# A change to a kernel

A Trainium2 kernel in raw Bass. Each change is traced through the code before it is run; then its result is given, and at the end why.

## The inputs

From the reference program:

~~~python
D_MODEL = 1024
BATCH = 1
SEQ = 256
DEPTH = 2
D_RNN = D_MODEL
RG_HEADS = 4
RG_BLOCK = D_RNN // RG_HEADS
RG_CONV_WIDTH = 4
RG_C = 8.0
D_CONV = D_MODEL
CONV_KERNEL = 31
D_FF = D_MODEL * 7 // 2
N_EXPERTS = 8
TOP_K = 2
D_FF_EXPERT = D_MODEL * 7 // 2
RMS_EPS = 1e-6
LN_EPS = 1e-5
kernel_name = "hybrid_rglru_conformer_moe_trunk"
_drawn_inputs = setup_inputs
def setup_inputs(seed: int = 0) -> dict:
    key = jax.random.key(seed)
    ks = jax.random.split(key, 32)
    f32 = jnp.float32
    n_even = (DEPTH + 1) // 2
    n_odd = DEPTH // 2
    def nrm(k, shape, fan_in):
        return jax.random.normal(k, shape, f32) * (fan_in ** -0.5)
    def small(k, shape, scale=0.02):
        return jax.random.normal(k, shape, f32) * scale
    u = jax.random.uniform(ks[11], (n_even, D_RNN), f32, minval=0.9, maxval=0.999)
    rec_lambda = jnp.log(u) - jnp.log1p(-u)
    return {
        "x": jax.random.normal(ks[0], (BATCH, SEQ, D_MODEL), f32),
        "norm_mix": 1.0 + small(ks[1], (DEPTH, D_MODEL)),
        "norm_ffn": 1.0 + small(ks[2], (DEPTH, D_MODEL)),
        "norm_out": 1.0 + small(ks[3], (D_MODEL,)),
        "rec_w_in": nrm(ks[4], (n_even, D_MODEL, 2 * D_RNN), D_MODEL),
        "rec_conv_w": nrm(ks[5], (n_even, RG_CONV_WIDTH, D_RNN), RG_CONV_WIDTH),
        "rec_conv_b": small(ks[6], (n_even, D_RNN)),
        "rec_gate_a_w": nrm(ks[7], (n_even, RG_HEADS, RG_BLOCK, RG_BLOCK), RG_BLOCK),
        "rec_gate_a_b": small(ks[8], (n_even, RG_HEADS, RG_BLOCK)),
        "rec_gate_x_w": nrm(ks[9], (n_even, RG_HEADS, RG_BLOCK, RG_BLOCK), RG_BLOCK),
        "rec_gate_x_b": small(ks[10], (n_even, RG_HEADS, RG_BLOCK)),
        "rec_lambda": rec_lambda,
        "rec_w_out": nrm(ks[12], (n_even, D_RNN, D_MODEL), D_RNN),
        "ffn_w_gate_up": nrm(ks[13], (n_even, D_MODEL, 2 * D_FF), D_MODEL),
        "ffn_w_down": nrm(ks[14], (n_even, D_FF, D_MODEL), D_FF),
        "cnv_w_pw1": nrm(ks[15], (n_odd, D_MODEL, 2 * D_CONV), D_MODEL),
        "cnv_b_pw1": small(ks[16], (n_odd, 2 * D_CONV)),
        "cnv_dw_w": nrm(ks[17], (n_odd, CONV_KERNEL, D_CONV), CONV_KERNEL),
        "cnv_dw_b": small(ks[18], (n_odd, D_CONV)),
        "cnv_ln_g": 1.0 + small(ks[19], (n_odd, D_CONV)),
        "cnv_ln_b": small(ks[20], (n_odd, D_CONV)),
        "cnv_w_pw2": nrm(ks[21], (n_odd, D_CONV, D_MODEL), D_CONV),
        "cnv_b_pw2": small(ks[22], (n_odd, D_MODEL)),
        "moe_router": nrm(ks[23], (n_odd, D_MODEL, N_EXPERTS), D_MODEL),
        "moe_w_gate_up": nrm(ks[24], (n_odd, N_EXPERTS, D_MODEL, 2 * D_FF_EXPERT), D_MODEL),
        "moe_w_down": nrm(ks[25], (n_odd, N_EXPERTS, D_FF_EXPERT, D_MODEL), D_FF_EXPERT),
    }
def setup_inputs(seed=0):
    import zlib
    import numpy as np
    out = dict(_drawn_inputs(seed))
    spreads = {}
    factors = {'norm_out': 27.07,
     'rec_gate_a_b': 8.0,
     'rec_gate_x_b': 8.0,
     'cnv_ln_b': 2.967,
     'cnv_b_pw1': 3.46,
     'cnv_dw_b': 2.718,
     'cnv_ln_g': 2.818}
    for name, (base, spread) in spreads.items():
        noise = np.random.default_rng([zlib.crc32(name.encode()), seed]).standard_normal(out[name].shape)
        drawn = base * np.exp(spread * noise) if base else spread * noise
        out[name] = __import__('jax').numpy.asarray(drawn.astype(out[name].dtype))
    for name, factor in factors.items():
        out[name] = (out[name] * factor).astype(out[name].dtype)
    return out
~~~

## The kernel

This version passes the check below. Parts that the changes do not touch are left out, as marked.

~~~python
import concourse.bass as bass
from concourse import mybir
from contextlib import ExitStack
F32 = mybir.dt.float32
F32R = mybir.dt.float32r
I32 = mybir.dt.int32
ACT = mybir.ActivationFunctionType
ALU = mybir.AluOpType
AX = mybir.AxisListType
P = 128
D = 1024
SEQ = 256
TT = SEQ // P
KT = D // P
FF = D * 7 // 2
NC = 512
NB = FF // NC
HEADS = 4
NE = 8
# ... lines 20 to 23 left out
RAW = 6
PARTS = 3
UNIT = 2048
BLOCK_UNITS = 6
EXPERT_UNITS = NB * BLOCK_UNITS
V_MIX, V_FFN, V_CW, V_CB, V_GA, V_GX, V_LAM = 0, 2, 4, 8, 9, 10, 11
# ... lines 30 to 35 left out
U_FFN = 14
U_PW1 = U_FFN + EXPERT_UNITS
# ... lines 38 to 45 stand in the diff
        def sem(name):
            return ctx.enter_context(nc.semaphore(name))
# ... lines 48 to 52 left out
        res = sb("res", [P, TT, D])
# ... lines 54 to 62 left out
        with ExitStack() as s:
# ... lines 64 to 66 left out
            rtmp = sb("rtmp", [P, KT, SEQ], F32, s)
# ... lines 68 to 72 left out
            rg = sb("rg", [P, KT, SEQ], F32, s)
            ig = sb("ig", [P, KT, SEQ], F32, s)
            root = sb("root", [P, KT, SEQ], F32, s)
            sp = sb("sp", [P, 8, KT], F32, s)
        with ExitStack() as s:
            normed_f = sb("normed_f", [P, TT, D], F32, s)
# ... lines 79 to 84 left out
            xs_hi = sb("xs_hi", [P, TT, D], F32R, s)
            xs_lo = sb("xs_lo", [P, TT, D], F32R, s)
            xe_hi = sb("xe_hi", [P, KT, P], F32R, s)
            xe_lo = sb("xe_lo", [P, KT, P], F32R, s)
            pick = sb("pick", [P, TT, P], F32R, s)
            place_e = sb("place_e", [P, TT, P], F32R, s)
            with ExitStack() as s2:
                routed_t = sb("routed_t", [P, 4, NC], F32, s2)
            ye_hi = sb("ye_hi", [P, D], F32R, s)
            ye_lo = sb("ye_lo", [P, D], F32R, s)
            zeros = sb("zeros", [P, NC], F32R, s)
            iota = sb("iota", [P, 2 * P], F32, s)
            earlier = sb("earlier", [P, NE, NE], F32, s)
            upper = sb("upper", [P, P], F32, s)
            ones = sb("ones", [P, P], F32, s)
# ... lines 100 to 103 left out
            chosen = sb("chosen", [P, TT, NE], F32, s)
            gate = sb("gate", [P, TT, NE], F32, s)
            slot = sb("slot", [P, TT, NE + 1], F32, s)
            small = sb("small", [P, 8], F32, s)
            most = sb("most", [P, 1], I32, s)
        with ExitStack() as s:
            normed_c = sb("normed_c", [P, TT, D], F32, s)
# ... lines 111 to 113 left out
            dw = sb("dw", [P, KT, SEQ], F32, s)
            sq = sb("sq", [P, KT, SEQ], F32, s)
# ... lines 116 to 124 left out
        ps = ctx.enter_context(nc.psum_tensor("ps", [P, 8, NC], F32))
        unit_landed = [sem(f"unit_landed{i}") for i in range(RAW)]
        hi_ready, lo_ready, units_used = sem("hi_ready"), sem("lo_ready"), sem("units_used")
# ... lines 128 to 134 left out
        dve_step = sem("dve_step")
# ... lines 136 to 139 left out
        y_out, r_out, i_out, gated = sem("y_out"), sem("r_out"), sem("i_out"), sem("gated")
        lam_exp, lam_ready, tau_ready, root_ready = sem("lam_exp"), sem("lam_ready"), sem("tau_ready"), sem("root_ready")
        decay_ready = sem("decay_ready")
        lam_neg = sem("lam_neg")
        z_ready, z_hi_r, z_lo_r = sem("z_ready"), sem("z_hi_r"), sem("z_lo_r")
        res_ready = sem("res_ready")
        f_sil, f_hid, f_t, f_hthi, f_htlo = (sem(n) for n in ("f_sil", "f_hid", "f_t", "f_hthi", "f_htlo"))
        c_sig, c_u = sem("c_sig"), sem("c_u")
        diag_ready, diag_used, dw_done = sem("diag_ready"), sem("diag_used"), sem("dw_done")
        mean_t, centred, sq_ready, var_t, lnv_ready, lnr_ready, ln_done, silu_c = (sem(n) for n in (
# ... lines 150 to 152 left out
        xs_ready, xs_hi_r, xs_lo_r, xr_t, xr_out = sem("xs_ready"), sem("xs_hi_r"), sem("xs_lo_r"), sem("xr_t"), sem("xr_out")
        router_landed, router_ready, logit_rows_r = sem("router_landed"), sem("router_ready"), sem("logit_rows_r")
        logits_t, ranked, counted, exp_l, pick_r, pick_t, place_r = (sem(n) for n in (
            "logits_t", "ranked", "counted", "exp_l", "pick_r", "pick_t", "place_r"))
        lmax_r, most_r = sem("lmax_r"), sem("most_r")
        gathered, xe_hi_r, xe_lo_r = sem("gathered"), sem("xe_hi_r"), sem("xe_lo_r")
        m_sil, m_hid, m_t, m_hthi, m_htlo = (sem(n) for n in (
            "m_sil", "m_hid", "m_t", "m_hthi", "m_htlo"))
        ye_hi_r, ye_lo_r, scattered, added = (sem(n) for n in (
# ... lines 162 to 168 left out
        def half(mat, kh, col):
            return tile4(mat[kh * NC:(kh + 1) * NC, col:col + NC])
        rec_units = ([half(A["rec_w_in"][0], kh, D + g * NC) for g in range(2) for kh in range(2)]
                     + [half(A["rec_w_in"][0], kh, 0) for kh in range(2)]
                     + [A[n][0].rearrange("h (k p) j -> p (h k) j", p=P) for n in ("rec_gate_a_w", "rec_gate_x_w")]
# ... lines 174 to 180 stand in the diff
        moe_gu = A["moe_w_gate_up"][0]
        moe_dn = A["moe_w_down"][0].rearrange("e f n -> (e f) n")
        @block.sync
        def _(sp_):
            sp_.dma_start(res[:, 0, :], A["x"][0][0:P, :]).then_inc(x_landed, 16)
            sp_.dma_start(res[:, 1, :], A["x"][0][P:SEQ, :]).then_inc(x_landed, 16)
            def load(base, src, rounds=0):
                slot_n = base % RAW
                if base >= RAW:
                    sp_.wait_ge(lo_ready, base - (RAW - 1) + RAW * rounds)
# ... lines 191 to 274 left out
        def _(act):
# ... lines 276 to 278 left out
            def link(ins):
                steps[0] += 1
                ins.then_inc(act_step, 1)
                act.wait_ge(act_step, steps[0])
            def split_hi(base, rounds=0):
                slot_n, part = base % RAW, base % PARTS
                act.wait_ge(unit_landed[slot_n], 16 * (base // RAW + 1) + 16 * rounds)
                if base >= PARTS:
                    act.wait_ge(units_used, base - (PARTS - 1) + RAW * rounds)
                nc.scalar.activation(w_hi[:, part, :], raw[:, slot_n, :], ACT.Copy).then_inc(hi_ready, 1)
# ... lines 289 to 293 left out
            def norm_square(n, keep):
                for c in range(2):
                    if n:
                        act.wait_ge(res_ready, 2 * (n - 1) + c + 1)
# ... lines 298 to 300 left out
            def norm_hi(n, vrow):
                act.wait_ge(colv_ready, 1)
                for k in range(KT):
                    act.wait_ge(norm_t, 4 * n + k // 2 + 1)
# ... lines 305 to 313 stand in the diff
            def x_evac(g):
                act.wait_ge(units_used, 2 * g + 2)
                b = 4 - 4 * g
                nc.scalar.activation(xpad[:, 4 * g:4 * g + 4, REC_TAPS - 1:], ps[:, b:b + 4, 0:SEQ], ACT.Copy).then_inc(x_out, 1)
            def xc_round(g):
                act.wait_ge(conv_done, g + 1)
                nc.scalar.activation(xc_hi[:, 4 * g:4 * g + 4, :], xc[:, 4 * g:4 * g + 4, :], ACT.Copy).then_inc(xc_hi_r, 1)
            def y_evac(g, used):
                act.wait_ge(units_used, used)
# ... lines 323 to 334 left out
            split_hi(7)
            y_evac(0, 6)
            split_hi(8)
# ... lines 338 to 358 stand in the diff
            split_hi(12)
            act.wait_ge(z_ready, 2)
# ... lines 361 to 369 stand in the diff
                    nc.scalar.activation(sil[:, t, :], ps[:, 2 * t, :], ACT.Silu, scale=rstd[:, t:t + 1]).then_inc(f_sil, 1)
            def round_hidden(j):
                for t in range(TT):
                    act.wait_ge(f_t, TT * j + t + 1)
                    nc.scalar.activation(ht_hi[:, t, :, :], ps[:, 2 * t + 1, :].rearrange("p (q n) -> p q n", q=4),
                                         ACT.Copy).then_inc(f_hthi, 1)
# ... lines 376 to 388 left out
            split_hi(U_PW1), split_hi(U_PW1 + 1)
            norm_square(2, normed_c)
            split_hi(U_PW1 + 2)
# ... lines 392 to 407 stand in the diff
                    n = k * PE_TAPS + i
                    if n >= 4:
# ... lines 410 to 421 stand in the diff
                    g = k // 4
                    s = slice(4 * g, 4 * g + 4)
                    act.wait_ge(silu_c, k + 1)
                    nc.scalar.activation(z_hi[:, s, :], act_c[:, s, :], ACT.Copy).then_inc(cz_hi, 1)
            split_hi(U_PW2 + 3)
            act.wait_ge(res_ready, 5)
            half_squares(0, normed_f)
            act.wait_ge(res_ready, 6)
            act.dma_start(grow[:, :], A["norm_ffn"][1:2, :].broadcast_to([P, D])).then_inc(late_landed, 16)
            half_squares(1, normed_f)
# ... lines 432 to 452 stand in the diff
                        act.wait_ge(m_hid, s0 + s)
                    nc.scalar.activation(sil[:, 0, :], ps[:, 0, :], ACT.Silu).then_inc(m_sil, 1)
                def round_hidden(s):
                    act.wait_ge(m_t, s0 + 1 + s)
                    nc.scalar.activation(ht_hi[:, 0, :, :].rearrange("p q n -> p (q n)"), ps[:, 2, :],
                                         ACT.Copy).then_inc(m_hthi, 1)
                def round_output(e, used):
                    act.wait_ge(units_used, used)
                    nc.scalar.activation(ye_hi[:, :], ps[:, 4:6, :].rearrange("p b n -> p (b n)"), ACT.Copy).then_inc(ye_hi_r, 1)
                def keep_place(e, scattered_before):
                    if scattered_before is not None:
                        act.wait_ge(scattered, scattered_before)
                    act.wait_ge(pick_t, e + 1 + p * (NE + 1))
                    nc.scalar.activation(place_e[:, :, :].rearrange("p t n -> p (t n)"), ps[:, 3, 0:TT * P],
                                         ACT.Copy).then_inc(place_r, 1)
# ... lines 468 to 486 left out
                keep_place(0, None)
                with act.Fori(2, NB) as j:
                    step(0, j)
                tokens_in(1)
# ... lines 491 to 504 stand in the diff
            with act.If(crowd > P):
                expert_pass(1, N_UNITS)
            act.wait_ge(moe_over, 1)
            act.dma_start(grow[:, :], A["norm_out"].rearrange("(o n) -> o n", o=1).broadcast_to([P, D])).then_inc(gout_landed, 16)
# ... lines 509 to 511 left out
        def _(dve):
            steps = [0]
            def link(ins):
                steps[0] += 1
                ins.then_inc(dve_step, 1)
                dve.wait_ge(dve_step, steps[0])
            def split_lo(base, rounds=0):
                slot_n, part = base % RAW, base % PARTS
                dve.wait_ge(hi_ready, base + 1 + RAW * rounds)
                nc.vector.tensor_tensor(w_lo[:, part, :], raw[:, slot_n, :], w_hi[:, part, :].bitcast(F32),
                                        ALU.subtract).then_inc(lo_ready, 1)
            def mean_square(n):
                dve.wait_ge(squares, 2 * TT * (n + 1))
                nc.vector.scalar_tensor_tensor(out=var[:], in0=ss[:, 0, :], scalar=RMS_EPS, in1=ss[:, 1, :],
                                               op0=ALU.add, op1=ALU.add).then_inc(var_ready, 1)
            def norm_scale(n, keep):
                mean_square(n)
                dve.wait_ge(rstd_ready, n + 1)
                for c in range(2):
                    s = slice(c * NC, (c + 1) * NC)
                    for t in range(TT):
                        ins = nc.vector.tensor_scalar(keep[:, t, s], res[:, t, s], rstd[:, t:t + 1], None, ALU.mult)
                    ins.then_inc(normed_ready, 1)
# ... lines 535 to 592 left out
            link(nc.vector.scalar_tensor_tensor(out=sp[:, 6, :], in0=acc, scalar=2.0, in1=sp[:, 5, :],
                                                op0=ALU.mult, op1=ALU.add))
            nc.vector.tensor_scalar(sp[:, 7, :], sp[:, 6, :], 4.0, None, ALU.mult)
            nc.vector.tensor_scalar(sp[:, 0, :], sp[:, 6, :], -8.0, None, ALU.mult).then_inc(lam_ready, 1)
            split_lo(9), split_lo(10)
# ... lines 598 to 616 stand in the diff
                    dve.wait_ge(units_used, used - 1 + c)
                    for t in range(TT):
                        s = slice(c * NC, (c + 1) * NC)
                        ins = nc.vector.tensor_tensor(res[:, t, s], res[:, t, s], ps[:, bank + 2 * t + c, :], ALU.add)
# ... lines 621 to 628 stand in the diff
            ins.then_inc(router_ready, 1)
            def hidden_block(j, up_done):
                dve.wait_ge(units_used, up_done)
                for t in range(TT):
                    dve.wait_ge(f_sil, TT * j + t + 1)
                    nc.vector.scalar_tensor_tensor(out=hid[:, t, :], in0=ps[:, 2 * t + 1, :], scalar=rstd[:, t:t + 1],
                                                   in1=sil[:, t, :], op0=ALU.mult, op1=ALU.mult).then_inc(f_hid, 1)
            def rest_hidden(j):
                for t in range(TT):
                    dve.wait_ge(f_hthi, TT * j + t + 1)
                    nc.vector.tensor_tensor(ht_lo[:, t, :, :].rearrange("p q n -> p (q n)"), ps[:, 2 * t + 1, :],
                                            ht_hi[:, t, :, :].bitcast(F32).rearrange("p q n -> p (q n)"),
                                            ALU.subtract).then_inc(f_htlo, 1)
            split_lo(U_FFN + 3)
            dve.wait_ge(rstd_ready, 2)
            with dve.Fori(1, NB) as j:
# ... lines 645 to 649 left out
                for k in range(3, 6):
                    split_lo(first + k, j)
            split_lo(U_PW1 - 2), split_lo(U_PW1 - 1)
            hidden_block(NB - 1, U_PW1 - 2)
# ... lines 654 to 666 stand in the diff
                    nc.vector.scalar_tensor_tensor(
                        out=upad[:, k, DW_TAPS - 1:], in0=ps[:, 4 + i, 0:SEQ],
                        scalar=colv[:, k, V_PW:V_PW + 1], in1=sig[:, i, :], op0=ALU.add, op1=ALU.mult).then_inc(c_u, 1)
# ... lines 670 to 680 left out
            def join_taps(g):
                for k in range(4 * g, 4 * g + 4):
                    dve.wait_ge(diag_used, (k + 1) * PE_TAPS)
                    nc.vector.tensor_tensor(dw[:, k, :], dw[:, k, :], ps[:, k % 4, 0:SEQ], ALU.add).then_inc(dw_done, 1)
# ... lines 685 to 702 left out
            for g in range(2):
                s = slice(4 * g, 4 * g + 4)
                nc.vector.tensor_tensor(dw[:, s, :], dw[:, s, :], ps[:, 4:5, 0:SEQ].broadcast_to([P, 4, SEQ]),
                                        ALU.subtract).then_inc(centred, 1)
            for g in range(2):
                dve.wait_ge(sq_ready, g + 1)
                nc.vector.tensor_reduce(sq_sum[:, g, :], sq[:, 4 * g:4 * g + 4, :].rearrange("p k n -> p n k"),
                                        AX.X, ALU.add).then_inc(sq_sum_ready, 1)
            dve.wait_ge(var_t, 1)
            nc.vector.tensor_scalar(ln_var[:], ps[:, 5, 0:TT], LN_EPS, None, ALU.add).then_inc(lnv_ready, 1)
            dve.wait_ge(lnr_ready, 1)
            for t in range(TT):
# ... lines 715 to 723 stand in the diff
                dve.wait_ge(cz_hi, g + 1)
                nc.vector.tensor_tensor(z_lo[:, s, :], act_c[:, s, :], z_hi[:, s, :].bitcast(F32), ALU.subtract).then_inc(cz_lo, 1)
            split_lo(U_PW2 + 3)
# ... lines 727 to 731 left out
            mean_square(3)
            dve.wait_ge(rstd_ready, 4)
            dve.wait_ge(late_landed, 32)
# ... lines 735 to 743 stand in the diff
                ins = nc.vector.tensor_scalar(logit[:, t, :], ps[:, 1, t * NE:(t + 1) * NE], rstd[:, t:t + 1], None, ALU.mult)
            link(ins)
            for t in range(TT):
                other = logit[:, t:t + 1, :].broadcast_to([P, NE, NE])
# ... lines 748 to 754 left out
            link(nc.vector.tensor_tensor(cmp_gt[:, :, :, :].rearrange("p t a b -> p (t a b)"),
                                         cmp_gt[:, :, :, :].rearrange("p t a b -> p (t a b)"),
                                         cmp_eq[:, :, :, :].rearrange("p t a b -> p (t a b)"), ALU.add))
            link(nc.vector.tensor_reduce(rank[:, :, :].rearrange("p t e -> p (t e)"),
                                         cmp_gt[:, :, :, :].rearrange("p t a b -> p (t a) b"), AX.X, ALU.add))
            nc.vector.tensor_scalar(chosen[:, :, :], rank[:, :, :], 1.5, None, ALU.is_lt).then_inc(ranked, 1)
# ... lines 761 to 782 stand in the diff
                    for t in range(TT):
                        ins = nc.vector.tensor_scalar(pick[:, t, :], iota[:, p * P:(p + 1) * P],
# ... lines 785 to 795 stand in the diff
                    nc.vector.tensor_tensor(hid[:, 0, :], sil[:, 0, :], ps[:, 1, :], ALU.mult).then_inc(m_hid, 1)
                def rest_hidden(s):
                    dve.wait_ge(m_hthi, s0 + 1 + s)
                    nc.vector.tensor_tensor(ht_lo[:, 0, :, :].rearrange("p q n -> p (q n)"), ps[:, 2, :],
# ... lines 800 to 812 stand in the diff
                    for k in (0, 1):
                        split_lo(first - 2 + k, s)
                    if output_of_last:
                        rest_output(e - 1)
# ... lines 817 to 821 left out
                    for k in (4, 5):
                        split_lo(first - 2 + k, s)
                    hidden(s, first + 2 + RAW * s)
# ... lines 825 to 830 stand in the diff
                split_lo(first + 3)
                hidden(0, first + 4)
# ... lines 833 to 839 left out
                with dve.Fori(1, NE) as e:
                    step(e, 0)
                    step(e, 1, output_of_last=True)
                    make_pick(e + 1)
                    with dve.Fori(2, NB) as j:
# ... lines 845 to 855 stand in the diff
            with dve.If(crowd > P):
                expert_pass(1, N_UNITS)
            nc.vector.memset(small[:, 7:8], 0.0).then_inc(moe_over, 1)
# ... lines 859 to 861 left out
            for t in range(TT):
                nc.vector.scalar_tensor_tensor(out=normed_f[:, t, :], in0=res[:, t, :], scalar=rstd[:, t:t + 1],
                                               in1=grow[:, :], op0=ALU.mult, op1=ALU.mult).then_inc(out_ready, 1)
        @block.tensor
        def _(pe):
# ... lines 867 to 880 left out
            def channel_major(u0, banks, xt, fresh=None):
                for kh in range(2):
                    if fresh is not None:
                        pe.wait_ge(xt_lo_ready, fresh + 4 * (kh + 1))
                    u = u0 + kh
                    pe.wait_ge(lo_ready, u + 1)
                    q = u % PARTS
                    for nt in range(4):
                        for k in range(4):
                            c = slice(k * NC + nt * P, k * NC + nt * P + P)
                            ins = passes(ps[:, banks + nt, 0:SEQ], (w_hi[:, q, c], w_lo[:, q, c]),
                                         (xt[0][:, 4 * kh + k, :], xt[1][:, 4 * kh + k, :]),
                                         start=(kh == 0 and k == 0), stop=(kh == 1 and k == 3))
                    ins.then_inc(units_used, 1)
# ... lines 895 to 914 left out
            xt = (xt_hi, xt_lo)
# ... lines 916 to 966 left out
            def ffn_down(j, base, rounds=0, first=False):
                for c in range(2):
# ... lines 969 to 975 left out
                    ins.then_inc(units_used, 1)
# ... lines 977 to 987 left out
            ffn_down(NB - 1, U_PW1 - 2)
# ... lines 989 to 999 stand in the diff
                pe.wait_ge(c_u, k + 1)
                if k >= 4:
                    pe.wait_ge(dw_done, k - 3)
                for i in range(PE_TAPS):
                    n = k * PE_TAPS + i
                    pe.wait_ge(diag_ready, n + 1)
                    nc.tensor.matmul(ps[:, k % 4, 0:SEQ], diag[:, n % 4, :], upad[:, k, i:i + SEQ],
                                     start=(i == 0), stop=(i == PE_TAPS - 1)).then_inc(diag_used, 1)
# ... lines 1008 to 1032 left out
            ins.then_inc(logits_t, 1)
            pe.wait_ge(ranked, 1)
# ... lines 1035 to 1049 stand in the diff
                            ins = project(ps[:, bank, :], (xe_hi[:, kk, :], xe_lo[:, kk, :]), q, k,
                                          start=(kk == 0), stop=(kk == KT - 1), loose=False)
                        ins.then_inc(units_used, 1)
# ... lines 1053 to 1055 left out
                def down(s, base, rounds=0):
                    pe.wait_ge(m_htlo, s0 + 1 + s)
                    for c in range(2):
# ... lines 1059 to 1062 left out
                        ins.then_inc(units_used, 1)
                def gather(n):
                    pe.wait_ge(pick_r, n + 1 + p * (NE + 1))
                    for k in range(KT):
                        dst = ps[:, 6 + k // 4, (k % 4) * P:(k % 4 + 1) * P]
                        for t in range(TT):
# ... lines 1069 to 1084 stand in the diff
                                         skip_group_check=True)
                def step(e, j, scatter_last=False):
                    s = NB * e + j
                    pe.wait_ge(m_sil, s0 + s)
# ... lines 1089 to 1107 stand in the diff
                pe.wait_ge(place_r, n0 + 1)
                gather(1)
# ... lines 1110 to 1131 stand in the diff
            pe.wait_ge(most_r, 1)
            crowd = pe.value_load(most[0:1, 0:1], min_val=0, max_val=SEQ)
# ... lines 1134 to 1157 left out
~~~

## The check

Each version is built for the chip and then run in the instruction-level simulator with its race detector on. The run must end, and the outputs must be finite and agree with the reference within bounds. A version can fail by a data race, a semaphore race, a deadlock, NaN or inf, wrong values, a read of memory that it has not written, or a refusal by the build. The simulator fills memory that was never written with NaN and refuses most reads of bytes that still belong to an earlier tile. The race detector takes semaphore waits and drains, with what follows from them, as order. Queue order serves between TensorE's matmuls and transposes, except in the row-tile case below; on another engine it does not order a compute instruction's write after an earlier compute instruction's read, whatever the distance. It also counts as data races, when nothing orders them, two engines on one PSUM bank and 32-partition quadrant, reads included; two matmuls from different row tiles of one tiling mode into one bank and quadrant; and two Pool instructions in which different Q7 cores both read or both write the same 16 partitions, the cores being counted from each operand's start partition. A wait on an engine's compute instruction covers its earlier compute instructions. Most reads of SBUF or PSUM bytes last written under another tensor's name are refused, padding included.

## Change 1, to the kernel above

~~~diff
--- before.py
+++ after.py
@@ -38,8 +38,9 @@
 U_PW2 = U_PW1 + 8
 U_MOE = U_PW2 + 4
 N_UNITS = U_MOE + NE * EXPERT_UNITS
-TURN_BANKS = ((0, 1, 2, 3), (0, 2, 1, 3), (0, 1, 2, 3))
-PE_TAPS = 13
+TURN_BANKS = ((0, 1, 2, 3), (0, 2, 1, 3), (4, 6, 5, 7))
+LAST_BANKS = (6, 0)
+PE_TAPS = 14
 def build(nc, A, out):
     ctx = ExitStack()
     with ctx:
@@ -174,7 +175,7 @@
                      + [half(A["rec_w_in"][0], kh, NC) for kh in range(2)]
                      + [half(A["rec_w_out"][0], kh, g * NC) for kh in range(2) for g in range(2)])
         conv_units = ([half(A["cnv_w_pw1"][0], kh, side * D + g * NC)
-                       for g in range(2) for side in range(2) for kh in range(2)]
+                       for g in range(2) for side in (1, 0) for kh in range(2)]
                       + [half(A["cnv_w_pw2"][0], kh, g * NC) for kh in range(2) for g in range(2)])
         ffn_gu = A["ffn_w_gate_up"][0]
         ffn_dn = A["ffn_w_down"][0]
@@ -305,9 +306,9 @@
                     nc.scalar.activation(xt_hi[:, k, :], ps[:, TURN_BANKS[n][k // 2], (k % 2) * SEQ:(k % 2 + 1) * SEQ], ACT.Copy,
                                          scale=colv[:, k, vrow:vrow + 1]).then_inc(xt_hi_ready, 1)
             norm_square(0, normed)
-            split_hi(0), split_hi(1)
+            split_hi(0)
             norm_hi(0, V_MIX)
-            split_hi(2)
+            split_hi(1), split_hi(2)
             act.wait_ge(lam_neg, 1)
             nc.scalar.activation(sp[:, 1, :], sp[:, 0, :], ACT.Exp).then_inc(lam_exp, 1)
             split_hi(3)
@@ -338,21 +339,23 @@
             act.wait_ge(units_used, U_GATES + 1)
             gate_evac(0, rg, 0, V_GA, r_out)
             gate_evac(1, rg, 0, V_GA, r_out)
-            act.wait_ge(lam_ready, 1)
-            act.wait_ge(r_out, KT)
-            for k in range(KT):
-                nc.scalar.activation(rtmp[:, k, :], rg[:, k, :], ACT.Exp, scale=sp[:, 0, k:k + 1]).then_inc(decay_ready, 1)
             split_hi(9)
             act.wait_ge(units_used, U_GATES + 2)
             gate_evac(0, ig, 4, V_GX, i_out)
             gate_evac(1, ig, 4, V_GX, i_out)
-            for k in range(KT):
-                nc.scalar.activation(rg[:, k, :], rg[:, k, :], ACT.Tanh, scale=sp[:, 7, k:k + 1]).then_inc(tau_ready, 1)
+            split_hi(10)
+            act.wait_ge(lam_ready, 1)
+            act.wait_ge(r_out, KT)
             for g in range(2):
                 s = slice(4 * g, 4 * g + 4)
+                for k in range(4 * g, 4 * g + 4):
+                    nc.scalar.activation(rtmp[:, k, :], rg[:, k, :], ACT.Exp, scale=sp[:, 0, k:k + 1]).then_inc(decay_ready, 1)
+                for k in range(4 * g, 4 * g + 4):
+                    nc.scalar.activation(rg[:, k, :], rg[:, k, :], ACT.Tanh, scale=sp[:, 7, k:k + 1]).then_inc(tau_ready, 1)
                 act.wait_ge(tau_ready, 4 * g + 4)
                 nc.scalar.activation(root[:, s, :], rg[:, s, :], ACT.Sqrt).then_inc(root_ready, 1)
-                split_hi(10 + g)
+                if g == 0:
+                    split_hi(11)
             act.wait_ge(z_ready, 1)
             nc.scalar.activation(xc_hi[:, 0:4, :], yb[:, 0:4, :], ACT.Copy).then_inc(z_hi_r, 1)
             y_evac(1, U_Y1 + 2)
@@ -361,9 +364,9 @@
             nc.scalar.activation(xc_hi[:, 4:8, :], yb[:, 4:8, :], ACT.Copy).then_inc(z_hi_r, 1)
             split_hi(13)
             split_hi(14), split_hi(15)
+            norm_hi(1, V_FFN)
             norm_square(1, normed_f)
             split_hi(16)
-            norm_hi(1, V_FFN)
             def silu_gates(j, gate_done):
                 act.wait_ge(units_used, gate_done)
                 for t in range(TT):
@@ -392,16 +395,14 @@
             act.dma_start(bias_row[:, :], A["cnv_b_pw2"][0:1, :].broadcast_to([P, D])).then_inc(late_landed, 16)
             norm_hi(2, V_MIX + 1)
             split_hi(U_PW1 + 3)
-            for i in (4, 5):
-                split_hi(U_PW1 + i)
             for g in range(2):
-                act.wait_ge(units_used, U_PW1 + 4 * g + 4)
+                act.wait_ge(units_used, U_PW1 + 4 * g + 2)
                 for i in range(4):
                     if g:
                         act.wait_ge(c_u, i + 1)
                     nc.scalar.activation(sig[:, i, :], ps[:, i, 0:SEQ], ACT.Sigmoid,
                                          bias=colv[:, 4 * g + i, V_PW + 1:V_PW + 2]).then_inc(c_sig, 1)
-                for u in ((U_PW1 + 6, U_PW1 + 7, U_PW2, U_PW2 + 1) if g == 0 else (U_PW2 + 2,)):
+                for u in range(U_PW1 + 4 + 4 * g, U_PW1 + 8 + 4 * g - g):
                     split_hi(u)
             for k in range(KT):
                 for i in range(PE_TAPS):
@@ -410,12 +411,12 @@
                         act.wait_ge(diag_used, n - 3)
                     nc.scalar.activation(diag[:, n % 4, :], ident[:], ACT.Copy,
                                          scale=colv[:, k, V_DW + i:V_DW + i + 1]).then_inc(diag_ready, 1)
-            act.wait_ge(centred, 2)
             for g in range(2):
                 s = slice(4 * g, 4 * g + 4)
+                act.wait_ge(centred, g + 1)
                 nc.scalar.activation(sq[:, s, :], dw[:, s, :], ACT.Square).then_inc(sq_ready, 1)
             for k in range(KT):
-                act.wait_ge(ln_done, k // 4 + 1)
+                act.wait_ge(ln_done, k // 2 + 1)
                 nc.scalar.activation(act_c[:, k, :], sq[:, k, :], ACT.Silu, scale=colv[:, k, V_LNG:V_LNG + 1],
                                      bias=colv[:, k, V_LNB:V_LNB + 1]).then_inc(silu_c, 1)
                 if k % 4 == 3:
@@ -432,21 +433,24 @@
             for b in range(4):
                 act.wait_ge(xr_t, b + 1)
                 nc.scalar.activation(routed_t[:, b, :], ps[:, 4 + b, :], ACT.Copy).then_inc(xr_out, 1)
-            for t in range(TT):
-                act.wait_ge(xs_ready, t + 1)
-                nc.scalar.activation(xs_hi[:, t, :], normed_f[:, t, :], ACT.Copy).then_inc(xs_hi_r, 1)
+            act.wait_ge(xs_ready, 1)
+            nc.scalar.activation(xs_hi[:, 0, :], normed_f[:, 0, :], ACT.Copy).then_inc(xs_hi_r, 1)
             act.wait_ge(logits_t, 1)
             nc.scalar.activation(logit_rows[:, :], ps[0:NE, 0, 0:SEQ], ACT.Copy).then_inc(logit_rows_r, 1)
+            act.wait_ge(xs_ready, 2)
+            nc.scalar.activation(xs_hi[:, 1, :], normed_f[:, 1, :], ACT.Copy).then_inc(xs_hi_r, 1)
             act.wait_ge(lmax_r, 1)
             nc.scalar.activation(gate[:, :, :], gate[:, :, :], ACT.Exp).then_inc(exp_l, 1)
             def expert_pass(p, first):
                 n0, s0 = p * NE, p * NE * NB
+                y0, a0 = p * (NE + 1), p * TT * (NE + 1)
                 def tokens_in(n):
-                    act.wait_ge(gathered, n + 1 + p * (NE + 1))
                     if not isinstance(n, int) or n > 0:
                         act.wait_ge(units_used, RAW * (NB * n - 1) + first + 2)
-                    nc.scalar.activation(xe_hi[:, :, :].rearrange("p k n -> p (k n)"),
-                                         ps[:, 6:8, :].rearrange("p b n -> p (b n)"), ACT.Copy).then_inc(xe_hi_r, 1)
+                    for h in range(2):
+                        act.wait_ge(gathered, 2 * n + h + 1 + 2 * p * (NE + 1))
+                        nc.scalar.activation(xe_hi[:, 4 * h:4 * h + 4, :].rearrange("p k n -> p (k n)"),
+                                             ps[:, 6 + h, :], ACT.Copy).then_inc(xe_hi_r, 1)
                 def silu(s, gate_done):
                     act.wait_ge(units_used, gate_done)
                     if not isinstance(s, int):
@@ -491,14 +495,17 @@
                 with act.Fori(1, NE) as e:
                     step(e, 0)
                     step(e, 1, output_of_last=True)
-                    keep_place(e, TT * (n0 + e))
+                    keep_place(e, a0 + TT * e)
                     with act.Fori(2, NB) as j:
                         step(e, j)
                     tokens_in(e + 1)
                 last = first + NE * EXPERT_UNITS - 2
-                split_hi(last), split_hi(last + 1)
+                split_hi(last)
                 round_hidden(NE * NB - 1)
-                round_output(NE - 1, last + 2)
+                split_hi(last + 1)
+                for c in range(2):
+                    act.wait_ge(units_used, last + 1 + c)
+                    nc.scalar.activation(ye_hi[:, c * NC:(c + 1) * NC], ps[:, 4 + c, :], ACT.Copy).then_inc(ye_hi_r, 1)
             expert_pass(0, U_MOE)
             act.wait_ge(most_r, 1)
             crowd = act.value_load(most[0:1, 0:1], min_val=0, max_val=SEQ)
@@ -598,19 +605,19 @@
             for g in range(2):
                 s = slice(4 * g, 4 * g + 4)
                 dve.wait_ge(decay_ready, 4 * g + 4)
+                dve.wait_ge(gated, g + 1)
+                link(nc.vector.scalar_tensor_tensor(out=ig[:, s, :], in0=rtmp[:, s, :], scalar=1.0, in1=ig[:, s, :],
+                                                    op0=ALU.add, op1=ALU.mult))
                 dve.wait_ge(root_ready, g + 1)
-                link(nc.vector.scalar_tensor_tensor(out=root[:, s, :], in0=rtmp[:, s, :], scalar=1.0, in1=root[:, s, :],
-                                                    op0=ALU.add, op1=ALU.mult))
-                dve.wait_ge(gated, g + 1)
                 link(nc.vector.tensor_tensor(root[:, s, :], root[:, s, :], ig[:, s, :], ALU.mult))
                 for k in range(4 * g, 4 * g + 4):
                     ins = nc.vector.tensor_tensor_scan(rg[:, k, :], rtmp[:, k, :], root[:, k, :], 0.0, ALU.mult, ALU.add)
                 link(ins)
                 dve.wait_ge(y_out, g + 1)
                 nc.vector.tensor_tensor(yb[:, s, :], yb[:, s, :], rg[:, s, :], ALU.mult).then_inc(z_ready, 1)
-                split_lo(11 + g)
                 dve.wait_ge(z_hi_r, g + 1)
                 nc.vector.tensor_tensor(xc_lo[:, s, :], yb[:, s, :], xc_hi[:, s, :].bitcast(F32), ALU.subtract).then_inc(z_lo_r, 1)
+                split_lo(11 + g)
             split_lo(13), split_lo(14), split_lo(15)
             def add_residual(used, bank):
                 for c in range(2):
@@ -621,8 +628,8 @@
                     ins.then_inc(res_ready, 1)
             add_residual(U_FFN, 4)
             norm_lo(1, V_FFN)
+            mean_square(1)
             split_lo(16)
-            mean_square(1)
             dve.wait_ge(router_landed, 16)
             for e in range(NE):
                 ins = nc.vector.tensor_tensor(router[:, :, e], router[:, :, e], colv[:, :, V_FFN + 1], ALU.mult)
@@ -654,13 +661,13 @@
             rest_hidden(NB - 1)
             split_lo(U_PW1)
             add_residual(U_PW1, 4)
+            norm_scale(2, normed_c)
             split_lo(U_PW1 + 1)
-            norm_scale(2, normed_c)
-            split_lo(U_PW1 + 2)
             norm_lo(2, V_MIX + 1)
-            split_lo(U_PW1 + 3)
-            split_lo(U_PW1 + 4), split_lo(U_PW1 + 5)
+            for i in range(2, 6):
+                split_lo(U_PW1 + i)
             def glu(g):
+                dve.wait_ge(units_used, U_PW1 + 4 * g + 4)
                 for i in range(4):
                     k = 4 * g + i
                     dve.wait_ge(c_sig, k + 1)
@@ -715,9 +722,9 @@
                 ins = nc.vector.tensor_scalar(spread[:, t, :], ident[:], ln_rstd[:, t:t + 1], float(D), ALU.mult, ALU.mult)
             ins.then_inc(spread_r, 1)
             dve.wait_ge(lnb_t, 1)
-            for g in range(2):
-                s = slice(4 * g, 4 * g + 4)
-                nc.vector.tensor_tensor(sq[:, s, :], dw[:, s, :], ps[:, 6:7, 0:SEQ].broadcast_to([P, 4, SEQ]),
+            for k in range(0, KT, 2):
+                s = slice(k, k + 2)
+                nc.vector.tensor_tensor(sq[:, s, :], dw[:, s, :], ps[:, 6:7, 0:SEQ].broadcast_to([P, 2, SEQ]),
                                         ALU.mult).then_inc(ln_done, 1)
             for g in range(2):
                 s = slice(4 * g, 4 * g + 4)
@@ -735,9 +742,6 @@
             for t in range(TT):
                 nc.vector.scalar_tensor_tensor(out=normed_f[:, t, :], in0=res[:, t, :], scalar=rstd[:, t:t + 1],
                                                in1=grow[:, :], op0=ALU.mult, op1=ALU.mult).then_inc(xs_ready, 1)
-            for t in range(TT):
-                dve.wait_ge(xs_hi_r, t + 1)
-                nc.vector.tensor_tensor(xs_lo[:, t, :], normed_f[:, t, :], xs_hi[:, t, :].bitcast(F32), ALU.subtract).then_inc(xs_lo_r, 1)
             dve.wait_ge(consts, 9)
             dve.wait_ge(logits_t, 2)
             for t in range(TT):
@@ -761,22 +765,27 @@
             link(nc.vector.tensor_reduce(small[:, 0:TT], logit[:, :, :], AX.X, ALU.max))
             nc.vector.tensor_tensor(gate[:, :, :], logit[:, :, :], small[:, 0:TT].unsqueeze(2).broadcast_to([P, TT, NE]),
                                     ALU.subtract).then_inc(lmax_r, 1)
+            for t in range(TT):
+                dve.wait_ge(xs_hi_r, t + 1)
+                nc.vector.tensor_tensor(xs_lo[:, t, :], normed_f[:, t, :], xs_hi[:, t, :].bitcast(F32), ALU.subtract).then_inc(xs_lo_r, 1)
             link(nc.vector.memset(slot[:, :, NE:NE + 1], -1.0))
             dve.wait_ge(counted, 1)
             link(nc.vector.tensor_scalar(slot[:, :, 0:NE], ps[:, 6, 0:TT * NE].rearrange("p (t e) -> p t e", t=TT), 1.0, None, ALU.add))
             link(nc.vector.tensor_tensor(slot[:, :, 0:NE], slot[:, :, 0:NE], chosen[:, :, :], ALU.mult))
             link(nc.vector.tensor_scalar(slot[:, :, 0:NE], slot[:, :, 0:NE], 1.0, None, ALU.subtract))
-            dve.wait_ge(exp_l, 1)
-            dve.wait_ge(ranked, 1)
-            link(nc.vector.tensor_tensor(gate[:, :, :], gate[:, :, :], chosen[:, :, :], ALU.mult))
-            link(nc.vector.tensor_reduce(small[:, 2:2 + TT], gate[:, :, :], AX.X, ALU.add))
-            link(nc.vector.reciprocal(small[:, 4:4 + TT], small[:, 2:2 + TT]))
-            link(nc.vector.tensor_tensor(gate[:, :, :], gate[:, :, :],
-                                         small[:, 4:4 + TT].unsqueeze(2).broadcast_to([P, TT, NE]), ALU.mult))
-            link(nc.vector.tensor_reduce(small[:, 6:7], ps[:, 7, 0:NE], AX.X, ALU.max))
-            nc.vector.tensor_copy(most[:, :], small[:, 6:7]).then_inc(most_r, 1)
+            def softmax():
+                dve.wait_ge(exp_l, 1)
+                dve.wait_ge(ranked, 1)
+                link(nc.vector.tensor_tensor(gate[:, :, :], gate[:, :, :], chosen[:, :, :], ALU.mult))
+                link(nc.vector.tensor_reduce(small[:, 2:2 + TT], gate[:, :, :], AX.X, ALU.add))
+                link(nc.vector.reciprocal(small[:, 4:4 + TT], small[:, 2:2 + TT]))
+                link(nc.vector.tensor_tensor(gate[:, :, :], gate[:, :, :],
+                                             small[:, 4:4 + TT].unsqueeze(2).broadcast_to([P, TT, NE]), ALU.mult))
+                link(nc.vector.tensor_reduce(small[:, 6:7], ps[:, 2, 0:NE], AX.X, ALU.max))
+                nc.vector.tensor_copy(most[:, :], small[:, 6:7]).then_inc(most_r, 1)
             def expert_pass(p, first):
                 n0, s0 = p * NE, p * NE * NB
+                y0, a0 = p * (NE + 1), p * TT * (NE + 1)
                 def make_pick(n):
                     if not isinstance(n, int):
                         dve.wait_ge(pick_t, n + p * (NE + 1))
@@ -785,11 +794,11 @@
                                                       slot[:, t, bass.ds(n, 1)], None, ALU.is_equal)
                     ins.then_inc(pick_r, 1)
                 def tokens_in(n):
-                    dve.wait_ge(xe_hi_r, n + 1 + p * (NE + 1))
-                    nc.vector.tensor_tensor(xe_lo[:, :, :].rearrange("p k n -> p (k n)"),
-                                            ps[:, 6:8, :].rearrange("p b n -> p (b n)"),
-                                            xe_hi[:, :, :].bitcast(F32).rearrange("p k n -> p (k n)"),
-                                            ALU.subtract).then_inc(xe_lo_r, 1)
+                    for h in range(2):
+                        dve.wait_ge(xe_hi_r, 2 * n + h + 1 + 2 * p * (NE + 1))
+                        nc.vector.tensor_tensor(xe_lo[:, 4 * h:4 * h + 4, :].rearrange("p k n -> p (k n)"), ps[:, 6 + h, :],
+                                                xe_hi[:, 4 * h:4 * h + 4, :].bitcast(F32).rearrange("p k n -> p (k n)"),
+                                                ALU.subtract).then_inc(xe_lo_r, 1)
                 def hidden(s, up_done):
                     dve.wait_ge(m_sil, s0 + 1 + s)
                     dve.wait_ge(units_used, up_done)
@@ -800,13 +809,13 @@
                                             ht_hi[:, 0, :, :].bitcast(F32).rearrange("p q n -> p (q n)"),
                                             ALU.subtract).then_inc(m_htlo, 1)
                 def rest_output(e):
-                    dve.wait_ge(ye_hi_r, n0 + 1 + e)
+                    dve.wait_ge(ye_hi_r, y0 + 1 + e)
                     nc.vector.tensor_tensor(ye_lo[:, :], ps[:, 4:6, :].rearrange("p b n -> p (b n)"), ye_hi[:, :].bitcast(F32),
                                             ALU.subtract).then_inc(ye_lo_r, 1)
-                def add_output(e, t, bank=6):
-                    dve.wait_ge(scattered, TT * (n0 + e) + t + 1)
+                def add_output(e, t):
+                    dve.wait_ge(scattered, a0 + TT * e + t + 1)
                     nc.vector.scalar_tensor_tensor(
-                        out=res[:, t, :], in0=ps[:, bank:bank + 2, :].rearrange("p b n -> p (b n)"),
+                        out=res[:, t, :], in0=ps[:, 6:8, :].rearrange("p b n -> p (b n)"),
                         scalar=gate[:, t, bass.ds(e, 1)], in1=res[:, t, :], op0=ALU.mult, op1=ALU.add).then_inc(added, 1)
                 def step(e, j, output_of_last=False):
                     s = NB * e + j
@@ -825,6 +834,8 @@
                     if output_of_last:
                         add_output(e - 1, 1)
                 make_pick(0)
+                if p == 0:
+                    softmax()
                 for k in range(PARTS):
                     split_lo(first + k)
                 tokens_in(0)
@@ -845,11 +856,20 @@
                         step(e, j)
                     tokens_in(e + 1)
                 last = first + NE * EXPERT_UNITS - 2
-                split_lo(last), split_lo(last + 1)
+                split_lo(last)
                 rest_hidden(NE * NB - 1)
-                rest_output(NE - 1)
-                add_output(NE - 1, 0)
-                add_output(NE - 1, 1, bank=0)
+                split_lo(last + 1)
+                for c in range(2):
+                    s = slice(c * NC, (c + 1) * NC)
+                    dve.wait_ge(ye_hi_r, y0 + NE + c)
+                    nc.vector.tensor_tensor(ye_lo[:, s], ps[:, 4 + c, :], ye_hi[:, s].bitcast(F32), ALU.subtract).then_inc(ye_lo_r, 1)
+                for c in range(2):
+                    s = slice(c * NC, (c + 1) * NC)
+                    for t in range(TT):
+                        dve.wait_ge(scattered, a0 + TT * (NE - 1 + c) + t + 1)
+                        nc.vector.scalar_tensor_tensor(
+                            out=res[:, t, s], in0=ps[:, LAST_BANKS[t] + c, :], scalar=gate[:, t, NE - 1:NE],
+                            in1=res[:, t, s], op0=ALU.mult, op1=ALU.add).then_inc(added, 1)
             expert_pass(0, U_MOE)
             dve.wait_ge(most_r, 1)
             crowd = dve.value_load(most[0:1, 0:1], min_val=0, max_val=SEQ)
@@ -989,11 +1009,11 @@
             turn_tokens(normed_c, normed_ready, 2, TURN_BANKS[2], norm_t)
             for g in range(2):
                 if g:
+                    pe.wait_ge(c_sig, 4)
+                channel_major(U_PW1 + 4 * g, 0, xt, fresh=None if g else 2 * KT)
+                if g:
                     pe.wait_ge(c_u, 4)
-                else:
-                    pe.wait_ge(res_ready, 4)
-                channel_major(U_PW1 + 4 * g, 4, xt, fresh=None if g else 2 * KT)
-                channel_major(U_PW1 + 4 * g + 2, 0, xt)
+                channel_major(U_PW1 + 4 * g + 2, 4, xt)
             pe.wait_ge(consts, 5)
             pe.wait_ge(c_sig, KT)
             for k in range(KT):
@@ -1035,15 +1055,18 @@
             nc.tensor.matmul(ps[:, 6, 0:NE], upper[:], chosen[:, 0, :], start=True, stop=True)
             nc.tensor.matmul(ps[:, 6, NE:2 * NE], ones[:], chosen[:, 0, :], start=True, stop=False)
             nc.tensor.matmul(ps[:, 6, NE:2 * NE], upper[:], chosen[:, 1, :], start=False, stop=True)
-            nc.tensor.matmul(ps[:, 7, 0:NE], ones[:], chosen[:, 0, :], start=True, stop=False)
-            nc.tensor.matmul(ps[:, 7, 0:NE], ones[:], chosen[:, 1, :], start=False, stop=True).then_inc(counted, 1)
+            nc.tensor.matmul(ps[:, 2, 0:NE], ones[:], chosen[:, 0, :], start=True, stop=False)
+            nc.tensor.matmul(ps[:, 2, 0:NE], ones[:], chosen[:, 1, :], start=False, stop=True).then_inc(counted, 1)
             def expert_pass(p, first):
                 n0, s0 = p * NE, p * NE * NB
+                y0, a0 = p * (NE + 1), p * TT * (NE + 1)
                 def weights(base, rounds=0):
                     pe.wait_ge(lo_ready, base + 1 + RAW * rounds)
                     return base % PARTS
-                def gate_or_up(bank, base, rounds=0):
+                def gate_or_up(bank, base, rounds=0, tokens=None):
                     for kh in range(2):
+                        if tokens is not None:
+                            pe.wait_ge(xe_lo_r, tokens + kh)
                         q = weights(base + kh, rounds)
                         for k in range(4):
                             kk = 4 * kh + k
@@ -1069,16 +1092,19 @@
                             for part, x in enumerate((xs_hi, xs_lo)):
                                 ins = nc.tensor.matmul(dst, x[:, t, k * P:(k + 1) * P], pick[:, t, :],
                                                        start=(t == 0 and part == 0), stop=(t == TT - 1 and part == 1))
-                    ins.then_inc(gathered, 1)
+                        if k % 4 == 3:
+                            ins.then_inc(gathered, 1)
                     for t in range(TT):
                         ins = nc.tensor.transpose(ps[:, 3, t * P:(t + 1) * P], pick[:, t, :].bitcast(F32), ident[:])
                     ins.then_inc(pick_t, 1)
-                def scatter(t, bank=6):
-                    for c in range(2):
-                        for part, y in enumerate((ye_hi, ye_lo)):
-                            ins = nc.tensor.matmul(ps[:, bank + c, :], place_e[:, t, :], y[:, c * NC:(c + 1) * NC],
-                                                   start=(part == 0), stop=(part == 1))
-                    ins.then_inc(scattered, 1)
+                def scatter_half(t, c, bank):
+                    for part, y in enumerate((ye_hi, ye_lo)):
+                        ins = nc.tensor.matmul(ps[:, bank + c, :], place_e[:, t, :], y[:, c * NC:(c + 1) * NC],
+                                               start=(part == 0), stop=(part == 1))
+                    return ins
+                def scatter(t):
+                    scatter_half(t, 0, 6)
+                    scatter_half(t, 1, 6).then_inc(scattered, 1)
                 def open_output():
                     for c in range(2):
                         nc.tensor.matmul(ps[:, 4 + c, :], zeros[:, 0:P], zeros[:, :], start=True, stop=False,
@@ -1089,19 +1115,18 @@
                     gate_or_up(0, first - 2, s)
                     if scatter_last:
                         pe.wait_ge(place_r, n0 + e)
-                        pe.wait_ge(ye_lo_r, n0 + e)
+                        pe.wait_ge(ye_lo_r, y0 + e)
                         scatter(0)
                     turn(s - 1)
                     gate_or_up(1, first, s)
                     if scatter_last:
-                        pe.wait_ge(added, TT * (n0 + e) - 1)
+                        pe.wait_ge(added, a0 + TT * e - 1)
                         scatter(1)
                         open_output()
                     down(s - 1, first + 2, s)
                 gather(0)
-                pe.wait_ge(xe_lo_r, 1 + p * (NE + 1))
                 open_output()
-                gate_or_up(0, first)
+                gate_or_up(0, first, tokens=1 + 2 * p * (NE + 1))
                 gate_or_up(1, first + 2)
                 with pe.Fori(1, 2) as j:
                     step(0, j)
@@ -1110,22 +1135,23 @@
                 with pe.Fori(2, NB) as j:
                     step(0, j)
                 with pe.Fori(1, NE) as e:
-                    pe.wait_ge(xe_lo_r, e + 1 + p * (NE + 1))
+                    pe.wait_ge(xe_lo_r, 2 * e + 2 + 2 * p * (NE + 1))
                     step(e, 0)
                     step(e, 1, scatter_last=True)
                     pe.wait_ge(place_r, n0 + e + 1)
-                    pe.wait_ge(added, TT * (n0 + e))
+                    pe.wait_ge(added, a0 + TT * e)
                     gather(e + 1)
                     with pe.Fori(2, NB) as j:
                         step(e, j)
                 last = first + NE * EXPERT_UNITS - 2
                 turn(NE * NB - 1)
                 down(NE * NB - 1, last)
-                pe.wait_ge(xe_lo_r, (p + 1) * (NE + 1))
-                pe.wait_ge(ye_lo_r, n0 + NE)
-                scatter(0)
-                scatter(1, bank=0)
-                pe.wait_ge(added, TT * (n0 + NE))
+                pe.wait_ge(xe_lo_r, 2 * (p + 1) * (NE + 1))
+                for c in range(2):
+                    pe.wait_ge(ye_lo_r, y0 + NE + c)
+                    for t in range(TT):
+                        scatter_half(t, c, LAST_BANKS[t]).then_inc(scattered, 1)
+                pe.wait_ge(added, a0 + TT * (NE + 1))
             pe.wait_ge(xs_lo_r, TT)
             pe.wait_ge(consts, 9)
             expert_pass(0, U_MOE)
~~~

### Trace

1. The hunks, in order.
 - `TURN_BANKS[2]` becomes (4,6,5,7). `LAST_BANKS` is new. `PE_TAPS` goes from 13 to 14.
 - pw1 units load side 1 first.
 - ACT start: `split_hi(1)` moves behind `norm_hi(0)`.
 - RG block on ACT: Exp and Tanh now run per group after both gate evacuations; `split_hi(10)` moves up.
 - `norm_hi(1)` moves before `norm_square(1)`.
 - pw1 on ACT: sigmoid threshold and split ranges change.
 - LayerNorm: `centred` is waited per group, and `ln_done` has four increments.
 - MoE on ACT: `xs_hi` order, half-wise `tokens_in`, a split last output, and bases `y0`, `a0`.
 - DVE: RG order, `mean_square(1)`, pw1 splits, a `glu` wait, later `xs_lo`, `softmax` as a function, tail by column half.
 - PE: pw1 banks, count in bank 2, two `gathered` per gather, `scatter_half`.

2. pw1 banks. Transposes go to banks 4 to 7. `add_residual(U_PW1, 4)` read those banks before `norm_scale(2)`, and the PE transposes follow `normed_ready`, so they are free. Side 1 (units U_PW1, +1) goes to banks 0 to 3, where `sig` reads with bias `V_PW + 1`. Side 0 goes to banks 4 to 7, where `glu` reads. The removed `res_ready` 4 is implied by `normed_ready`. Could unit +2 overwrite transposes still being read? `fresh=2*KT` at kh=1 needs `xt_lo_ready` 24, so all eight were read.

3. pw1 progress. ACT g=0 waits for U_PW1+2, then splits +4 to +7. `split_hi(+7)` needs `units_used` +5, so PE unit +4 must finish. That unit needs `c_sig` 4 (already issued) and `split_lo(+4)`, which DVE runs before `glu(0)`. ACT g=1 waits for +6, then splits +8 to +10; the last needs +8, from units 6 and 7 after `c_u` 4. DVE's calls between the two `glu` are left out. The printed part has no cycle. The bank 0 rewrite for g=1 follows `c_sig` 4, the bank 4 rewrite follows `c_u` 4, and the tap matmuls follow `c_sig` 8.

4. LayerNorm. `centred` 1 covers `dw[:, 0:4]`, all that ACT reads first. Increments of `ln_done` come at k=0,2,4,6; ACT needs k//2+1 = 1,1,2,2,3,3,4,4. The pairs match.

5. Start and FFN entry. `norm_hi(0)` now precedes `split_hi(1)`. A cycle would need DVE to wait for `hi_ready` 2 before `norm_scale(0)`; those lines are left out. `norm_hi(1)` depends on `norm_t` from PE, not on the squares. `mean_square(1)` after `norm_lo(1)` needs `squares` 16, which ACT reaches after `norm_hi(1)`.

6. RG unit progress. `split_hi(10)` needs `units_used` 8, already awaited. `split_hi(11)` needs 9. DVE `split_lo(11)` follows `z_hi_r` 1, which ACT gives after `z_ready` 1. `y_evac(1)` needs 10, from unit 9 through `split_lo(9)`. `split_hi(12)` needs 10. No cycle.

7. RG data on DVE. `ig` is rewritten after `decay_ready` and `gated`, linked, then multiplied into `root` after `root_ready`. Algebra is unchanged: (rtmp+1)·ig·root. The scan writes `rg` after Sqrt's read, by `root_ready`.

8. RG data on ACT. For g=0 the queue is `activation(rtmp[:, k, :], rg[:, k, :], ACT.Exp, ...)` for k=0..3, then `activation(rg[:, k, :], rg[:, k, :], ACT.Tanh, ...)` for k=0..3. Does anything order Tanh's write of `rg[:, 0, :]` after Exp's read of it? The last waits before are `lam_ready` 1 and `r_out` 8. Both precede Exp: `r_out` 8 covers the gate write, `lam_ready` 1 DVE's writes of `sp`, and neither covers Exp's read. The next wait is `tau_ready` 4, after all four Tanh. No `decay_ready` wait stands on ACT. For g=1 the wait `tau_ready` 4 and those in `split_hi(11)` precede Exp 4..7; between Exp 4..7 and Tanh 4..7 there is again none.

9. Does queue order close it? The Trainium skill's PSUM page calls the ScalarE queue strict FIFO, and its ScalarE page says that back-to-back ACTIVATEs overlap by about 93 ns. The check's rule does not take queue order on this engine for a write after an earlier read. So Exp k=3 reading and Tanh k=3 writing the same 256 columns are unordered, as are the other seven pairs. Before the change `split_hi(9)`, the wait for `units_used` 8 and two `gate_evac` calls stood between Exp and Tanh. The printed waits there do not by themselves prove completion of Exp, and the body of `gate_evac` is left out. How the earlier order was supplied cannot be settled from print; in the new code even those waits are gone from between.

10. MoE prologue. The count matmul goes to bank 2 because `softmax` now runs after `make_pick(0)`, when `gather(0)` may write bank 7. Bank 2 is next written by `turn(0)`, behind `hidden(0)` on DVE, which follows softmax. DVE's bank 6 read of the counts precedes `pick_r` 1. `lmax_r` precedes the `xs_lo` waits, and ACT reaches `xs_hi` 1 after `logits_t` 1; no cycle.

11. Gather counts. Nine gathers give 18 per pass. `tokens_in(n)` needs 2n+h+1+18p: 1,2 for n=0 and 17,18 for n=8. PE waits 1 and 2 in `gate_or_up(0, first, tokens=...)`, 2e+2 in the loop (4 at e=1, 16 at e=7), and 18 at the end. ACT reads bank 6 while PE writes bank 7, different banks.

12. Output counts. `ye_hi_r` has 7 whole plus 2 halves, 9 per pass, matching `y0`; the last waits are 8 and 9. `scattered`: 14 plus 4. The DVE tail waits 15,16,17,18 in PE's order (c, t). `added` ends at 18, as `a0 + TT * (NE + 1)`. `keep_place(e)` needs 2e, reached by the second scatter for e-1. The last scatters use banks 6, 0, 7, 1, each read apart from the one being written. ACT reads bank 4 at `last + 1` while PE works on bank 5.

13. Weighing. Counts, banks and progress close. What remains is the same-engine write after read on `rg` from step 8, met in the first block on every schedule. The unexplained order in the earlier version leaves real doubt. The forecast is a data race between ACT's Exp reads and Tanh writes of `rg`.

Verdict before the run: it fails with a data race (chance of passing: 40 in 100).

### Result

The version passed the check.

## Why change 1 passed

A near version failed with a data race:

~~~text
PsumBankConflict: PSUM bank conflict (core 0): DVE READ(ps) and the earlier PE WRITE(ps) both use PSUM bank 7, partitions 0-31, and nothing orders them: the earlier instruction is PE instruction #2353 and engine DVE is only synchronized with PE instructions through #2333.
Prior Instruction I-4949 :  PE Matmult out=[dt.float32@ps_set+3584:[[4096, 128], [1, 128]]] in=[dt.float32r@pick_set+128:[[256, 128], [1, 128]], dt.float32r@xs_lo_set+1536:[[2048, 128], [1, 128]]] start_tensor_calc=False stop_tensor_calc=True tile_size=(128, 128) tile_position=(0, 0) 
[cut]
~~~

From that version to this one:

~~~diff
--- before.py
+++ after.py
@@ -782,5 +782,5 @@
                 link(nc.vector.tensor_tensor(gate[:, :, :], gate[:, :, :],
                                              small[:, 4:4 + TT].unsqueeze(2).broadcast_to([P, TT, NE]), ALU.mult))
-                link(nc.vector.tensor_reduce(small[:, 6:7], ps[:, 7, 0:NE], AX.X, ALU.max))
+                link(nc.vector.tensor_reduce(small[:, 6:7], ps[:, 2, 0:NE], AX.X, ALU.max))
                 nc.vector.tensor_copy(most[:, :], small[:, 6:7]).then_inc(most_r, 1)
             def expert_pass(p, first):
@@ -1056,6 +1056,6 @@
             nc.tensor.matmul(ps[:, 6, NE:2 * NE], ones[:], chosen[:, 0, :], start=True, stop=False)
             nc.tensor.matmul(ps[:, 6, NE:2 * NE], upper[:], chosen[:, 1, :], start=False, stop=True)
-            nc.tensor.matmul(ps[:, 7, 0:NE], ones[:], chosen[:, 0, :], start=True, stop=False)
-            nc.tensor.matmul(ps[:, 7, 0:NE], ones[:], chosen[:, 1, :], start=False, stop=True).then_inc(counted, 1)
+            nc.tensor.matmul(ps[:, 2, 0:NE], ones[:], chosen[:, 0, :], start=True, stop=False)
+            nc.tensor.matmul(ps[:, 2, 0:NE], ones[:], chosen[:, 1, :], start=False, stop=True).then_inc(counted, 1)
             def expert_pass(p, first):
                 n0, s0 = p * NE, p * NE * NB
~~~

The easiest place to break was the read of the token count. `softmax()` now runs after `make_pick(0)`, whose `pick_r` lets the PE start `gather(0)`, and that gather writes banks 6 and 7. The near version still read the count from `ps[:, 7, 0:NE]`. Its message names a PE matmul at offset 3584 = 7 × 512, with operands `pick` and `xs_lo`: the k=4, t=1 matmul of a gather. The DVE read is likely the count's `tensor_reduce`; the message gives no opcode. This version puts both count matmuls and the reduce on bank 2.

Printed lines keep bank 2 safe. `gather(0)` writes banks 6, 7 and 3. Before `turn(0)`, the PE runs `gate_or_up(0, first, ...)`, which needs `lo_ready`. DVE gives it in `split_lo(first + k)`, after `softmax()`, and by the check's rule that wait covers earlier DVE instructions. The bank 6 count reads stay before `pick_r`.

The same rule, one PSUM bank and quadrant used by two unordered engines, stands in the check and the message, and in the Trainium skill's PSUM page.

For `rg`, the run shows only that the Exp and Tanh pair was not reported. The printed lines do not explain why.

The trace in hindsight. Steps 8 and 9 turned `rg` into the finding. Step 9 took "queue order does not order a write after an earlier read" as likely to fire on Exp reading `rg[:, k, :]` and Tanh rewriting it in place. No run reported that pair. It already stood in the passing kernel: between its two loops were `split_hi(9)`, the wait for `U_GATES + 2` and `gate_evac`, and no printed wait there depends on Exp. PE units 6 and 7 were fed before Exp. That should have lowered the confidence; step 9 saw it, and step 13 counted it as doubt but still forecast a race. Why the detector is silent remains unexplained, and chip behaviour is not run.

Step 5 is also wrong: `mean_square(1)` waits for `2 * TT * (n + 1)` = 8 squares, not 16; its conclusion stands. Step 10 reached the real risk and closed it soundly through DVE order, though the earlier `lo_ready` wait closes it sooner.

To carry over. When a PSUM read is moved behind the increment that releases another engine, check which banks that engine writes next. If a suspected unordered pair already stands in the passing kernel with no printed wait between, count that against a forecast of failure.
